# A change to a kernel

A Trainium2 kernel in raw Bass. Each change is traced through the code before it is run; then its result is given, and at the end why.

## The inputs

From the reference program:

~~~python
D_MODEL = 1024
BATCH = 1
SEQ = 1024
DEPTH = 1
DEC_BATCH = 1
DEC_SEQ = 32
PAST_LEN = 128
CHUNK = 64
Q_BLOCK = 128
T_BLOCK = 256
N_MEM = 256
EPS = 1e-6
NEG_INF = -1e30
MLA_HEADS = 8
MLA_Q_LORA = 384
MLA_KV_LORA = 256
MLA_NOPE = 64
MLA_ROPE = 32
MLA_V = 64
ROPE_THETA = 10000.0
MLA_SCALE = (MLA_NOPE + MLA_ROPE) ** -0.5
DIFF_HEADS = 8
DIFF_DH = 32
DIFF_V = 2 * DIFF_DH
DIFF_SCALE = DIFF_DH ** -0.5
MEM_HEADS = 4
MEM_DH = 128
MEM_SCALE = MEM_DH ** -0.5
PEER_HEADS = 8
PEER_NKEYS = 128
PEER_EXPERTS = PEER_NKEYS * PEER_NKEYS
PEER_DKEY = 256
PEER_HALF = PEER_DKEY // 2
PEER_TOPK = 16
BR_A = MLA_HEADS * MLA_V
BR_B = DIFF_HEADS * DIFF_V
BR_M = MEM_HEADS * MEM_DH
IN_SIZES = (MLA_Q_LORA, MLA_KV_LORA, MLA_ROPE, DIFF_HEADS * 2 * DIFF_DH, DIFF_HEADS * 2 * DIFF_DH, BR_B, BR_M)
IN_WIDTH = MLA_Q_LORA + MLA_KV_LORA + MLA_ROPE + 3 * DIFF_HEADS * 2 * DIFF_DH + BR_M
kernel_name = "streaming_hybrid_mla_diffattn_peer_step"
~~~

The reference program's inputs, by name, type and shape:

~~~text
x_prompt: float32 [1, 1024, 1024]
x_sample: float32 [1, 32, 1024]
cache_mla_ckv: float32 [1, 1, 128, 256]
cache_mla_krope: float32 [1, 1, 128, 32]
cache_diff_k: float32 [1, 1, 128, 8, 64]
cache_diff_v: float32 [1, 1, 128, 8, 64]
cache_mem_k: float32 [1, 1, 256, 4, 128]
cache_mem_v: float32 [1, 1, 256, 4, 128]
mem_prompt: float32 [1, 256, 1024]
norm_mix: float32 [1, 1024]
w_in: float32 [1, 1024, 2720]
mla_q_norm: float32 [1, 384]
w_uq: float32 [1, 384, 768]
mla_kv_norm: float32 [1, 256]
w_uk: float32 [1, 256, 512]
w_uv: float32 [1, 256, 512]
diff_lq1: float32 [1, 32]
diff_lk1: float32 [1, 32]
diff_lq2: float32 [1, 32]
diff_lk2: float32 [1, 32]
diff_subln: float32 [1, 64]
norm_mem: float32 [1, 1024]
w_mem_kv: float32 [1, 1024, 1024]
w_br_a: float32 [1, 512, 1024]
w_br_b: float32 [1, 512, 1024]
w_br_m: float32 [1, 512, 1024]
w_gate: float32 [1, 1024, 3072]
b_gate: float32 [1, 3072]
w_o: float32 [1, 1024, 1024]
norm_ffn: float32 [1, 1024]
peer_wq: float32 [1, 1024, 2048]
peer_subkeys: float32 [1, 8, 2, 128, 128]
peer_u: float32 [1, 16384, 1024]
peer_v: float32 [1, 16384, 1024]
norm_final: float32 [1024]
~~~

## The kernel

This version passes the check below. Parts that the changes do not touch are left out, as marked.

~~~python
# ... lines 1 to 4 stand in the diff
from concourse import mybir
F32 = mybir.dt.float32
I32 = mybir.dt.int32
U32 = mybir.dt.uint32
ALU = mybir.AluOpType
ACT = mybir.ActivationFunctionType
AX = mybir.AxisListType.X
P = 128
D = 1024
DC = D // P
SEQ, DEC, PAST = 1024, 32, 128
TOK = SEQ + DEC
TILES = -(-TOK // P)
ROWS = TILES * P
PAD_ROWS = ROWS + 2 * P
CACHE = ROWS
KEYS = ROWS + PAST
MEM = 256
EPS = 1e-6
# ... lines 24 to 29 stand in the diff
MEM_HEADS, MDH = 4, 128
MLA_SCALE = QK ** -0.5
DIFF_SCALE = DDH ** -0.5
MEM_SCALE = MDH ** -0.5
CHUNK = 64
TOPK = 16
KEY_TILES = SEQ // P
SAMPLE = KEY_TILES
# ... lines 38 to 47 stand in the diff
HALF_BR = BR // 2
A_CHUNKS = [(Z_CQ, Q_LORA), (Z_KV, KV_LORA + ROPE)]
A_CHUNKS += [(lo + HALF_BR * i, HALF_BR) for lo in (Z_DQ, Z_MQ, Z_DK, Z_DV) for i in range(2)]
class Span:
    def __init__(self, i, tiles, place):
        self.i, self.tiles, self.nt, self.place = i, list(tiles), len(tiles), place
        self.sample = SAMPLE in tiles
        self.prompt = self.nt - self.sample
        self.rows = [min(P, TOK - t * P) for t in tiles]
        self.lo, self.n, self.width = place * P, sum(self.rows), self.nt * P
        self.keys = (max(t for t in tiles if t < SAMPLE) + 1) * P
        self.cols = slice(self.lo, self.lo + self.width)
    def own(self, k):
        return slice(self.tiles[k] * P, (self.tiles[k] + 1) * P)
RUNS = ((0, 1), (2, 3, 4, SAMPLE), (5, 6, 7))
SPANS = [Span(i, run, sum(len(r) for r in RUNS[:i])) for i, run in enumerate(RUNS)]
ORDER = [t for run in RUNS for t in run]
STAGES = [(sp.i, name) for sp in SPANS for name in ("inputs", "memory", "attend", "merge", "out", "score")
          if name != "memory" or sp.i == 0]
# ... lines 67 to 72 stand in the diff
class InputsOrder:
    def __init__(self, sp):
        nt = sp.nt
# ... lines 76 to 84 left out
        at = self.units.index(("dk", 2 * nt - 1)) + 1
        self.units[at:at] = [("dkturn", i) for i in range(nt)]
        mm = [(name, i) for i in range(nt) for name in ("cq", "kv")]
        turn = [("h", 2 * i + j) for i in range(nt) for j in range(2)]
# ... lines 89 to 100 left out
        self.turn = {key: n for n, key in enumerate(turn)}
# ... lines 102 to 105 left out
        self.turns, self.mms = len(turn), len(mm)
# ... lines 107 to 114 left out
class AttendOrder:
    BLOCKS = 4
    def __init__(self, sp):
        self.nt, self.jobs, self.slots = sp.nt, [], []
        for g in range(PAIRS):
            for kind, heads in (("mla", 2), ("diff", 2), ("mem", 1)):
                for u in range(heads):
                    for t in sp.tiles:
                        keys = MEM if kind == "mem" else (t + 1) * P if t < KEY_TILES else SAMPLE_KEYS
                        self.jobs.append((g, kind, u, t, keys, len(self.slots)))
# ... lines 125 to 131 stand in the diff
                self.turn[j] = self.turns
                self.turns += self.groups(j)
# ... lines 134 to 142 left out
    def slots_of(self, j):
        return 2 if self.jobs[j][1] == "diff" else 1
A_OF = [InputsOrder(sp) for sp in SPANS]
C_OF = [AttendOrder(sp) for sp in SPANS]
UNITS = 2 * BRANCHES
D_UNITS = (DC // 2) * UNITS
# ... lines 149 to 155 stand in the diff
BLOCK = 2 * TOPK
V_LAG = 48
STEPS = U_SLOTS + V_LAG + 4
AHEAD = 1
GOAL = 24 + 4 * TOPK
QUADS = BLOCK // 4
GROUP = [(at, t, h) for at, t in enumerate(ORDER) for h in range(2 if t == SAMPLE else HEADS)]
FIRST = [next(n for n, g in enumerate(GROUP) if g[0] == at) for at in range(TILES)] + [GROUPS_ALL]
# ... lines 164 to 166 left out
    return next(sp for sp in SPANS if t in sp.tiles)
def tile_end(at):
    return FIRST[at + 1] * TOPK - 1 + V_LAG
class Kernel:
    def __init__(self, nc, ctx, a, s):
        self.nc, self.a, self.s, self.ctx = nc, a, s, ctx
        self.memory()
        self.semaphores()
# ... lines 175 to 181 stand in the diff
        self.ident = keep("ident", [P, P])
# ... lines 183 to 188 stand in the diff
        self.g_o, self.neg_lam = keep("g_o", [P, VD]), keep("neg_lam", [P, 1])
        self.lam_sum, self.lam_exp, self.subln = keep("lam_sum", [P, 2]), keep("lam_exp", [P, 2]), keep("subln", [P, VD])
        self.A, self.C, self.D, self.E, self.F = [], [], [], [], []
        with ExitStack() as ctx:
# ... lines 193 to 202 stand in the diff
                    self.A.append(self.inputs_memory(ctx, sp, sb))
            with ExitStack() as outer:
# ... lines 205 to 213 stand in the diff
                    self.E.append(self.out_memory(inner, sp, sb))
                with ExitStack() as inner:
                    self.F.append(self.score_memory(inner, sp, sb, first))
                self.E[-1]["h2T"] = self.F[-1]["h2T"] = h2T
        def psum(name, cols):
            return self.ctx.enter_context(nc.psum_tensor(name, [P, cols], F32))
        self.ps_s = [psum(f"scores{i}", D) for i in range(2)]
# ... lines 221 to 226 stand in the diff
        m["w_uq"] = sb(ctx, f"A_w_uq{i}", [P, Q_LORA // P, HEADS * QK])
        m["w_uk"], m["w_uv"] = (sb(ctx, f"A_w_{n}{i}", [P, KV_LORA // P, BR]) for n in ("uk", "uv"))
# ... lines 229 to 232 left out
        m["ms"], m["root"], m["rs"] = (sb(ctx, f"A_{n}{i}", [P, 3 * nt]) for n in ("ms", "root", "rs"))
# ... lines 234 to 242 left out
        m["flat"] = [sb(ctx, f"A_flat{i}_{k}", [P, 512]) for k in range(2)]
        m["q_sb"], m["k_sb"] = sb(ctx, f"A_q_sb{i}", [P, HEADS, QK]), sb(ctx, f"A_k_sb{i}", [P, HEADS, QK])
        m["kT"], m["qT"] = sb(ctx, f"A_kT{i}", [P, HEADS, P]), sb(ctx, f"A_qT{i}", [P, HEADS, P])
# ... lines 246 to 250 left out
        for name, shape in (("w_kv", [P, DC, 2 * BR]),
                            ("g_mem", [P, D]), ("cmk", [P, 2, BR]), ("cdk", [P, BR]), ("ckv", [P, KV_LORA]), ("ckr", [P, ROPE]),
                            ("sub", [P, 2 * HEADS, P]), ("mem", [P, 2, D]), ("mn", [P, 2, D]), ("ms", [P, 2]), ("root", [P, 2]),
                            ("rs", [P, 2]), ("memT", [P, 2, DC, P]), ("ckvT", [P, KV_LORA]), ("cmkT", [P, MEM_HEADS, MEM]),
                            ("mkT", [P, MEM_HEADS, MEM]), ("cdkT", [P, 4, P]), ("subT", [P, 2 * HEADS, P]), ("k_sb", [P, HEADS, QK]),
                            ("v_sb", [P, BR]), ("kT", [P, HEADS, P]), ("mk", [P, 2, BR]), ("mv", [P, 2, BR])):
            m[name] = sb(ctx, f"B_{name}", shape)
        return m
    def attend_memory(self, ctx, sp, sb):
# ... lines 260 to 266 stand in the diff
        m["q_diff"], m["k_diff"] = sb(ctx, f"C_q_diff{i}", [P, sp.width]), sb(ctx, f"C_k_diff{i}", [P, kw])
# ... lines 268 to 270 left out
        top = max(sp.keys, MEM)
        m["probs"] = [sb(ctx, f"C_probs{i}_{k}", [P, top]) for k in range(6)]
# ... lines 273 to 298 stand in the diff
        m["w_q"] = [first[0], sb(ctx, f"F_w_q{i}_1", [P, DC, QUERY])]
        m["skT"] = [first[1][:, 0:2, 0:P], sb(ctx, f"F_skT{i}_1", [P, 2, P])]
        m["qT"] = [sb(ctx, f"F_qT{i}_{k}", [P, 2, sp.n]) for k in range(2)]
# ... lines 302 to 327 left out
        self.ms, self.root, self.rs = keep("G_ms", [P, 1]), keep("G_root", [P, 1]), keep("G_rs", [P, 1])
    def semaphores(self):
        nc = self.nc
        def sem(name):
# ... lines 332 to 337 stand in the diff
            sem(n) for n in ("iota_done", "dist_done", "dist_cut", "lam_summed", "lam_exped"))
        self.a_x, self.a_w, self.a_up, self.a_g = two("a_x"), two("a_w"), sem("a_up"), sem("a_g")
        self.a_squares, self.a_roots, self.a_normed = sem("a_squares"), sem("a_roots"), sem("a_normed")
# ... lines 341 to 344 left out
        self.a_k_out, self.a_q_out, self.a_dkT_out = sem("a_k_out"), sem("a_q_out"), sem("a_dkT_out")
# ... lines 346 to 349 left out
        self.b_keys, self.b_stored = sem("b_keys"), sem("b_stored")
        self.c_mla, self.c_vmla, self.c_diff, self.c_mem = two("c_mla"), sem("c_vmla"), sem("c_diff"), sem("c_mem")
# ... lines 352 to 359 stand in the diff
            sem(n) for n in ("e_projected", "e_added", "e_squares", "e_roots"))
        self.e_normed, self.e_turned, self.e_turn_out = sem("e_normed"), sem("e_turned"), sem("e_turn_out")
# ... lines 362 to 379 left out
        self.c_slot0 = sums([len(o.slots) for o in C_OF])
        self.c_job0 = sums([len(o.jobs) for o in C_OF])
        self.c_mix0 = sums([o.mixed[-1] for o in C_OF])
        self.c_turn0 = sums([o.turns for o in C_OF])
# ... lines 384 to 393 left out
        for sp in SPANS:
# ... lines 395 to 409 left out
        for sp in SPANS:
# ... lines 411 to 429 left out
        for _ in dense:
# ... lines 431 to 435 left out
        for _ in steps:
# ... lines 437 to 439 left out
        for sp in SPANS:
# ... lines 441 to 448 left out
        at = AT[i, name]
# ... lines 450 to 456 left out
    def pool(self, pool):
# ... lines 458 to 461 left out
        pool.affine_select(out=ident[:, :], in_=ident[:, :], compare_op=ALU.not_equal, fill=1.0, base=0,
                           pattern=[[-1, P]], channel_multiplier=1).then_inc(self.made, 1)
# ... lines 464 to 470 left out
        pool.iota(steps, pattern=[[1, D]], base=P - D, channel_multiplier=-1).then_inc(self.iota_done, 1)
# ... lines 472 to 477 stand in the diff
        for k in range(U_SLOTS + V_LAG):
# ... lines 479 to 487 left out
            if v >= 0:
# ... lines 489 to 491 left out
                if v >= SLOTS_G and v % 4 == 0:
# ... lines 493 to 498 stand in the diff
    def load_x(self, eng, sp, t):
# ... lines 500 to 502 left out
    def load_w_in(self, eng, sp, c):
        lo, n = A_CHUNKS[c]
# ... lines 505 to 515 left out
    def inputs_sp(self, eng, sp):
        m, o, a, s, i, nt = self.A[sp.i], A_OF[sp.i], self.a, self.s, sp.i, sp.nt
# ... lines 518 to 536 left out
        eng.wait_ge(self.a_turn_out, self.a_turn0[i] + 2 * nt)
# ... lines 538 to 543 stand in the diff
            n = o.mm[key]
            eng.wait_ge(self.a_act, self.a_act0[i] + o.taken[n])
        for name, u in o.units:
            own = sp.own(u // 2 if name in ("dk", "dv") else u % nt)
# ... lines 548 to 551 left out
            elif name == "ups":
                taken(("v", u))
# ... lines 554 to 562 stand in the diff
                eng.dma_start(s[name + "T"][u, :, sp.cols], m["flat"][k % 2][:, 0:sp.width]).then_inc(self.a_flat_out[k % 2], 16)
# ... lines 564 to 572 left out
            else:
                turned(("dkT", u))
# ... lines 575 to 580 stand in the diff
        eng.wait_ge(self.a_k_out, 16 * done)
        eng.wait_ge(self.a_q_out, 16 * done)
# ... lines 583 to 587 left out
        m, o, i, nt = self.A[sp.i], A_OF[sp.i], sp.i, sp.nt
# ... lines 589 to 670 left out
    def inputs_act(self, act, sp):
        m, o, i, nt = self.A[sp.i], A_OF[sp.i], sp.i, sp.nt
# ... lines 673 to 688 left out
        def take(key, dst, width, scale=1.0):
            n = o.mm[key]
            act.wait_ge(self.a_mm, self.a_mm0[i] + n + 1)
            src = self.ps_m[n % 4][:, 0:width]
            if len(dst.shape) == 3:
                src = src.rearrange("p (h d) -> p h d", d=dst.shape[2])
            act.activation(dst, src, ACT.Copy, scale=scale).then_inc(self.a_act, 1)
# ... lines 696 to 703 left out
        for name, u in o.units:
# ... lines 705 to 721 left out
            elif name in ("dq", "mq"):
# ... lines 723 to 729 stand in the diff
                    act.wait_ge(self.a_row_out, 32 * done0 + 16 * nt)
# ... lines 731 to 738 left out
        m, o, i, nt = self.A[sp.i], A_OF[sp.i], sp.i, sp.nt
# ... lines 740 to 754 left out
            dve.scalar_tensor_tensor(out=xn[:, :], in0=x[:, :], scalar=m["rs"][:, t:t + 1], in1=m["g_mix"][:, :],
                                     op0=ALU.mult, op1=ALU.mult).then_inc(self.a_normed, 1)
# ... lines 757 to 799 left out
                dve.scalar_tensor_tensor(out=kv[:, 0:KV_LORA], in0=kv[:, 0:KV_LORA], scalar=m["rs"][:, 2 * nt + u:2 * nt + u + 1],
                                         in1=self.g_kv[:, :], op0=ALU.mult, op1=ALU.mult)
# ... lines 802 to 832 left out
    def memory_sp(self, eng, sp):
# ... lines 834 to 836 left out
        cache = slice(CACHE, CACHE + PAST)
        eng.wait_ge(self.b_turn_out, 3)
        eng.dma_start(s["mkT"][1].rearrange("h p n -> p h n"), m["cmkT"][:, :, :]).then_inc(self.b_stored, 16)
        eng.dma_start(s["dkT"].rearrange("c p n -> p c n")[:, :, cache], m["cdkT"][:, :, :]).then_inc(self.b_stored, 16)
# ... lines 841 to 847 stand in the diff
        eng.wait_ge(self.b_turn_out, 16)
        eng.dma_start(s["mkT"][0].rearrange("h p n -> p h n"), m["mkT"][:, :, :]).then_inc(self.b_stored, 16)
# ... lines 850 to 856 left out
        def turn(blocks, top=P):
# ... lines 858 to 908 left out
        def copy(dst, width, top=P):
# ... lines 910 to 931 left out
    def memory_dve(self, dve, sp):
# ... lines 933 to 954 left out
            dve.tensor_copy(dst, self.ps_m[(n + 1) % 4]).then_inc(self.b_mm_out, 1)
# ... lines 956 to 964 stand in the diff
        def tiles(src):
            return src.rearrange("(t p) n -> p t n", p=P)
        def load_keys(buf, top, src, c, signal):
            parts = [(0, 0, sp.keys)] + [(sp.keys, CACHE, PAST), (sp.keys + PAST, SEQ, DEC)] * sp.sample
            for lo, src_lo, n in parts:
                eng.dma_start(buf[0:top, lo:lo + n], src[c, :, src_lo:src_lo + n]).then_inc(signal, 16)
        def load_values(buf, rows, cache, g, signal):
            cols = slice(g * P, (g + 1) * P)
# ... lines 973 to 979 left out
        for g in range(PAIRS):
            done = self.c_job0[i] + (g - 1) * o.n
# ... lines 982 to 989 stand in the diff
            if g:
                eng.wait_ge(self.c_weighed, done + o.last["diff"] + 1)
# ... lines 992 to 997 left out
            for k, v in enumerate((s["mv"], a["cache_mem_v"])[0:o.mems]):
                eng.dma_start(m["k_mem"][:, k, :], s["mkT"][k, g, :, :]).then_inc(self.c_mem, 16)
                eng.dma_start(m["v_mem"][:, k, :, :], tiles(v)[:, :, g * P:(g + 1) * P]).then_inc(self.c_mem, 16)
# ... lines 1001 to 1014 stand in the diff
            if at < 0:
# ... lines 1016 to 1020 left out
        def scores(j):
            g, kind, u, t, keys, slot = jobs[j]
# ... lines 1023 to 1030 left out
            lo = 0 if t < SAMPLE else sp.keys
            for k in range(o.slots_of(j)):
                free_slot(slot + k)
            for c in range(0, keys, 512):
# ... lines 1035 to 1041 stand in the diff
                    else:
                        lhs, rhs = m["q_mem"][:, q], m["k_mem"][:, int(t == SAMPLE), :]
# ... lines 1044 to 1061 left out
        def weigh(j):
            g, kind, u, t, keys, _ = jobs[j]
# ... lines 1064 to 1070 stand in the diff
                if kind == "mem":
                    v = m["v_mem"][:, int(t == SAMPLE), b, :]
# ... lines 1073 to 1079 stand in the diff
            at = o.o_turn[g]
            for kind in ("mla", "diff", "mem"):
# ... lines 1082 to 1106 left out
            yield
# ... lines 1108 to 1117 stand in the diff
            act.wait_ge(self.c_maxed, self.c_job0[i] + j + 1)
            for k in range(o.slots_of(j)):
                col, at = 2 * (j % 4) + k, slot + k
# ... lines 1121 to 1126 stand in the diff
            if j >= 2:
                act.wait_ge(self.c_weighed, self.c_job0[i] + j - 1)
            for n, c in enumerate(range(0, keys, o.BLOCKS * P)):
                act.wait_ge(self.c_turned, self.c_turn0[i] + o.turn[j] + n + 1)
                full = min(keys, c + o.BLOCKS * P) // P * P - c
                src = ps_t[(o.turn[j] + n) % banks]
                if full:
                    last = act.activation(m["pT"][j % 2][:, c:c + full], src[:, 0:full], ACT.Copy)
                if (keys - c) % P and keys - c < o.BLOCKS * P:
# ... lines 1136 to 1158 stand in the diff
            if j + 2 < len(jobs):
                exp(j + 2)
            k = j - o.last["diff"] - 2
            if k >= 0 and k % o.n == 0:
                act.wait_ge(self.c_squares, PAIRS * i + k // o.n + 1)
                act.activation(m["o_root"][:, :], m["o_ms"][:, :], ACT.Sqrt).then_inc(self.c_roots, 1)
# ... lines 1165 to 1228 stand in the diff
            dve.drain()
            dve.tensor_scalar(m["o_ms"][:, :], o_rs[:, :], 1.0 / VD, EPS, ALU.mult, ALU.add).then_inc(self.c_squares, 1)
        def norm_o(g):
# ... lines 1232 to 1234 left out
            n = 2 * nt
# ... lines 1236 to 1264 stand in the diff
    def merge_sp(self, eng, sp):
# ... lines 1266 to 1278 stand in the diff
        m, a, cols = self.D[sp.i], self.a, slice(2 * P * g, 2 * P * (g + 1))
# ... lines 1280 to 1285 left out
    def merge_pe(self, pe, sp):
# ... lines 1287 to 1289 left out
        for unit in range(D_UNITS):
# ... lines 1291 to 1298 left out
                pe.wait_ge(self.d_gated, D_UNITS * i + unit - 1)
# ... lines 1300 to 1306 stand in the diff
            yield
# ... lines 1308 to 1338 left out
    def load_w_o(self, eng, m, chunks):
        for c in chunks:
            eng.dma_start(m["w_o"][c][:, :], self.a["w_o"][c * P:(c + 1) * P, :]).then_inc(self.e_w[c], 16)
# ... lines 1342 to 1348 stand in the diff
            r = sp.rows[t]
            own = slice(sp.tiles[t] * P, sp.tiles[t] * P + r)
# ... lines 1351 to 1365 left out
        m, i, nt = self.E[sp.i], sp.i, sp.nt
# ... lines 1367 to 1395 left out
        m, i, nt = self.E[sp.i], sp.i, sp.nt
# ... lines 1397 to 1408 left out
        m, i, nt = self.E[sp.i], sp.i, sp.nt
# ... lines 1410 to 1427 left out
            dve.scalar_tensor_tensor(out=h2[0:r, :], in0=x1[0:r, :], scalar=m["rs"][0:r, p:p + 1], in1=m["g_ffn"][0:r, :],
                                     op0=ALU.mult, op1=ALU.mult).then_inc(self.e_normed, 1)
# ... lines 1430 to 1432 left out
        m, s, i, nt = self.F[sp.i], self.s, sp.i, sp.nt
# ... lines 1434 to 1461 left out
        m, i, nt, n = self.F[sp.i], sp.i, sp.nt, sp.n
# ... lines 1463 to 1488 left out
        m, i, nt, n = self.F[sp.i], sp.i, sp.nt, sp.n
# ... lines 1490 to 1500 left out
        m, i, nt = self.F[sp.i], sp.i, sp.nt
# ... lines 1502 to 1515 left out
        flat, flat_rest = (b[:, :, :].rearrange("p a b -> p (a b)") for b in (self.cand, self.cand_rest))
# ... lines 1517 to 1575 left out
        cols = slice(TOPK * (n % 2), TOPK * (n % 2 + 1))
# ... lines 1577 to 1639 left out
        _, t, h = GROUP[m]
        sp = span_of(t)
        per = 16 * (1 + sp.sample)
        last = 4 * h + 3 if t == SAMPLE else h
# ... lines 1644 to 1650 left out
        sp = span_of(t)
# ... lines 1652 to 1669 left out
        for lo, row in self.rows_of(t):
# ... lines 1671 to 1673 left out
        for lo, row in self.rows_of(ORDER[at]):
# ... lines 1675 to 1680 left out
        z, first = self.zw[b % 2], 4 if GROUP[2 * b][1] == SAMPLE else 0
# ... lines 1682 to 1686 left out
        src = self.wT[b % 2][:, :].rearrange("p (g i) -> p g i", i=QUADS)
# ... lines 1688 to 1725 left out
        for _ in range(AHEAD):
# ... lines 1727 to 1732 left out
    def weigh_rows(self, pe, quad):
        b, i = divmod(quad, QUADS)
        at = GROUP[2 * b][0]
        first, last_of = 2 * b == FIRST[at] and i == 0, 2 * b + 2 == FIRST[at + 1] and i == QUADS - 1
# ... lines 1737 to 1743 left out
        for half in range(2):
            cols = slice(512 * half, 512 * (half + 1))
            for c in range(4):
                lo = (c * QUADS + i) * 32
# ... lines 1748 to 1750 left out
def idle(eng, n):
    for _ in range(n):
# ... lines 1753 to 1761 stand in the diff
        k = Kernel(nc, ctx, a, s)
        block = ctx.enter_context(nc.Block())
        @block.gpsimd
        def _(pool):
            k.pool(pool)
        @block.sync
        def _(sp):
# ... lines 1769 to 1786 left out
    inv = (1.0 / (np.float32(10000.0) ** (np.arange(half, dtype=np.float32) / np.float32(half)))).astype(np.float32)
# ... lines 1788 to 1794 left out
    def take(name, array):
        arrays[f"in_{name}"] = array
        a[name] = nc.dram_tensor(f"in_{name}", array.shape, F32, kind="ExternalInput").ap()
# ... lines 1798 to 1815 left out
    outs = {name: nc.dram_tensor(f"out_{name}", shape, F32, kind="ExternalOutput").ap() for name, shape in
            (("y", (P + TOK, D)), ("ckv", (ROWS, KV_LORA)), ("krope", (ROWS, ROPE)), ("dk", (ROWS, BR)), ("dv", (ROWS, BR)),
             ("mk", (MEM, BR)), ("mv", (MEM, BR)))}
# ... lines 1819 to 1829 left out
~~~

## The check

Each version is built for the chip and then run in the instruction-level simulator with its race detector on. The run must end, and the outputs must be finite and agree with the reference within bounds. A version can fail by a data race, a semaphore race, a deadlock, NaN or inf, wrong values, a read of memory that it has not written, or a refusal by the build. The simulator fills memory that was never written with NaN and refuses most reads of bytes that still belong to an earlier tile. The race detector takes semaphore waits and drains, with what follows from them, as order. Queue order serves between TensorE's matmuls and transposes, except in the row-tile case below; on another engine it does not order a compute instruction's write after an earlier compute instruction's read, whatever the distance. It also counts as data races, when nothing orders them, two engines on one PSUM bank and 32-partition quadrant, reads included; two matmuls from different row tiles of one tiling mode into one bank and quadrant; and two Pool instructions in which different Q7 cores both read or both write the same 16 partitions, the cores being counted from each operand's start partition. A wait on an engine's compute instruction covers its earlier compute instructions. Most reads of SBUF or PSUM bytes last written under another tensor's name are refused, padding included.

## Change 1, to the kernel above

~~~diff
--- before.py
+++ after.py
@@ -1,4 +1,5 @@
 import itertools
+import math
 from contextlib import ExitStack
 import numpy as np
 import concourse.bass as bass
@@ -24,6 +25,7 @@
 HEADS = 8
 NOPE, ROPE, VD = 64, 32, 64
 QK = NOPE + ROPE
+MASKED = QK + SEQ // P
 Q_LORA, KV_LORA = 384, 256
 BR = 512
 DDH = 32
@@ -38,10 +40,10 @@
 SAMPLE_KEYS = PAST + DEC
 LAM_INIT = 0.8 - 0.6
 PAIRS = HEADS // 2
-ALIBI_STEP = 2.0 ** (-8.0 * 2 / HEADS)
 BRANCHES = 3
 QUERY = 2 * P
 LOWEST = -3.0e38
+HIGHEST = 3.0e38
 Z_CQ, Z_KV = 0, Q_LORA
 Z_DQ = Q_LORA + KV_LORA + ROPE
 Z_DK, Z_DV, Z_MQ = Z_DQ + BR, Z_DQ + 2 * BR, Z_DQ + 3 * BR
@@ -67,6 +69,8 @@
 AT = {stage: i for i, stage in enumerate(STAGES)}
 def sums(counts):
     return [sum(counts[:i]) for i in range(len(counts))]
+def slope(h):
+    return 2.0 ** (-8.0 * (h + 1) / HEADS)
 def reach(eng, sem, value, base=0):
     if value > 0:
         eng.wait_ge(sem, base + value)
@@ -125,7 +129,8 @@
                         self.slots += [kind] * (2 if kind == "diff" else 1)
         self.n = len(self.jobs) // PAIRS
         self.last = {k: max(i for i, j in enumerate(self.jobs[:self.n]) if j[1] == k) for k in ("mla", "diff", "mem")}
-        self.o_groups = -(-sp.nt // self.BLOCKS)
+        self.o_groups = 1
+        assert sp.nt <= self.BLOCKS
         self.turn, self.o_turn, self.turns = {}, {}, 0
         for j in range(len(self.jobs) + 2):
             if j < len(self.jobs):
@@ -149,7 +154,6 @@
 O_WIDTH = {"mla": VD, "diff": VD, "mem": MDH}
 W_O_HEAD = 3
 W_O_EARLY = 416
-BELOW_W_O = 23400
 SLOTS_G = 8
 GROUPS_ALL = KEY_TILES * HEADS + 2
 U_SLOTS = GROUPS_ALL * TOPK
@@ -175,7 +179,11 @@
         self.counts()
     def memory(self):
         nc = self.nc
+        self.top = 0
         def sb(ctx, name, shape, dt=F32):
+            n = math.prod(shape[1:])
+            self.top += n
+            ctx.callback(self.leave, n)
             return ctx.enter_context(nc.sbuf_tensor(name, shape, dt))
         def keep(name, shape, dt=F32):
             return sb(self.ctx, name, shape, dt)
@@ -183,6 +191,7 @@
         self.masks = keep("masks", [P, 8])
         self.ranks = keep("ranks", [P, TOPK])
         self.dist = keep("dist", [P, D])
+        self.q_scale = keep("q_scale", [P, PAIRS])
         self.cs = keep("cs", [P, TILES, ROPE])
         self.g_q, self.g_kv = keep("g_q", [P, Q_LORA]), keep("g_kv", [P, KV_LORA])
         self.b_gate = keep("b_gate", [P, BRANCHES, DC])
@@ -193,10 +202,9 @@
             self.A.append(self.inputs_memory(ctx, SPANS[0], sb))
             self.lam_in, self.lam_junk = sb(ctx, "lam_in", [P, 4, DDH]), sb(ctx, "lam_junk", [P, 2, DDH])
             self.B = self.memory_memory(ctx, sb)
+            self.k_mask = self.B["subT"][0:KEY_TILES, :, :].rearrange("p b n -> p (b n)")[:, 0:KEYS]
+            self.q_mask = self.B["memT"][0:KEY_TILES, :, :, :].rearrange("p k c n -> p (k c n)")[:, 0:ROWS]
         self.experts_memory(keep)
-        with ExitStack() as ctx:
-            sb(ctx, "below_w_o", [P, BELOW_W_O])
-            self.w_o_head = [sb(ctx, f"E_w_o_head{k}", [P, D]) for k in range(W_O_HEAD)]
         for sp in SPANS:
             if sp.i:
                 with ExitStack() as ctx:
@@ -205,9 +213,11 @@
                 first = sb(outer, f"DF_w{sp.i}", [P, DC, 2 * P]), sb(outer, f"DF_w_br{sp.i}", [P, 4, 2 * P])
                 with ExitStack() as ctx:
                     self.C.append(self.attend_memory(ctx, sp, sb))
+                    above_attend = self.top
                 mergedT = sb(outer, f"mergedT{sp.i}", [P, DC, sp.n])
                 with ExitStack() as inner:
-                    self.D.append(self.merge_memory(inner, sp, sb, first))
+                    self.D.append(self.merge_memory(inner, sp, sb, first, above_attend))
+                    self.C[-1]["oT"] = self.D[-1]["oT"]
                 self.D[-1]["mergedT"] = mergedT
                 h2T = sb(outer, f"h2T{sp.i}", [P, DC, sp.n])
                 with ExitStack() as inner:
@@ -221,6 +231,11 @@
         self.ps_t, self.ps_o, self.ps_y = psum("turn", 512), psum("o", 512), psum("y_sum", D)
         self.ps_m = [self.ps_s[i // 2][:, 512 * (i % 2):512 * (i % 2 + 1)] for i in range(4)]
         self.ps_2 = [self.ps_t[:, :], self.ps_o[:, :]]
+    def leave(self, n):
+        self.top -= n
+    def pad(self, ctx, name, top, sb):
+        if top > self.top:
+            sb(ctx, name, [P, top - self.top])
     def inputs_memory(self, ctx, sp, sb):
         m, i, nt = {}, sp.i, sp.nt
         m["hT"] = sb(ctx, f"A_hT{i}", [P, DC, sp.width])
@@ -260,7 +275,6 @@
         m, i, nt = {}, sp.i, sp.nt
         kw = sp.keys + (SAMPLE_KEYS if sp.sample else 0)
         vt = sp.keys // P + (2 if sp.sample else 0)
-        m["bias"] = [sb(ctx, f"C_bias{i}_{u}", [P, D]) for u in range(2)]
         m["q_mla"] = [sb(ctx, f"C_q_mla{i}_{u}", [P, sp.width]) for u in range(2)]
         m["k_mla"] = [sb(ctx, f"C_k_mla{i}_{u}", [P, kw]) for u in range(2)]
         m["v_mla"] = sb(ctx, f"C_v_mla{i}", [P, vt, P])
@@ -273,26 +287,33 @@
         m["pT"] = [sb(ctx, f"C_pT{i}_{k}", [P, max(top, 2 * P)]) for k in range(2)]
         m["o"] = {k: sb(ctx, f"C_o_{k}{i}", [P, nt, P]) for k in ("mla", "diff", "mem")}
         m["o_sq"] = sb(ctx, f"C_o_sq{i}", [P, nt * 2, VD])
-        m["oT"] = {k: sb(ctx, f"C_oT_{k}{i}", [P, nt, P]) for k in ("mla", "diff", "mem")}
         m["o_ms"], m["o_root"], m["o_rs"] = (sb(ctx, f"C_{n}{i}", [P, 2 * nt]) for n in ("o_ms", "o_root", "o_rs"))
-        for n in ("top", "ntop", "sums", "inv", "coef"):
+        for n in ("ntop", "sums", "inv", "coef"):
             m[n] = sb(ctx, f"C_{n}{i}", [P, 8])
         return m
-    def merge_memory(self, ctx, sp, sb, first):
+    def merge_memory(self, ctx, sp, sb, first, above_attend):
         m, i = {}, sp.i
-        m["hT"], m["oT"] = sb(ctx, f"D_hT{i}", [P, DC, sp.n]), sb(ctx, f"D_oT{i}", [P, BRANCHES * 4, sp.n])
+        m["hT"] = sb(ctx, f"D_hT{i}", [P, DC, sp.n])
         m["w_gate"] = [first[0]] + [sb(ctx, f"D_w_gate{i}_{b}", [P, DC, 2 * P]) for b in range(1, BRANCHES)]
         m["w_br"] = [first[1]] + [sb(ctx, f"D_w_br{i}_{b}", [P, 4, 2 * P]) for b in range(1, BRANCHES)]
         m["gate"] = [sb(ctx, f"D_gate{i}_{k}", [P, sp.n]) for k in range(2)]
         m["part"], m["acc"] = sb(ctx, f"D_part{i}", [P, sp.n]), [sb(ctx, f"D_acc{i}_{k}", [P, sp.n]) for k in range(2)]
+        m["w_o_at"] = self.top
+        m["w_o"] = [sb(ctx, f"DE_w_o{i}_{c}", [P, D]) for c in range(W_O_HEAD if sp.n <= W_O_EARLY else 0)]
+        self.pad(ctx, f"D_below_oT{i}", above_attend, sb)
+        m["oT"] = sb(ctx, f"CD_oT{i}", [P, BRANCHES * 4, sp.n])
         return m
     def out_memory(self, ctx, sp, sb):
         m, i = {}, sp.i
-        m["w_o"] = self.w_o_head + [sb(ctx, f"E_w_o{i}_{c}", [P, D]) for c in range(W_O_HEAD, DC)]
+        head, at = self.D[i]["w_o"], self.D[i]["w_o_at"]
+        m["w_o"] = head + [sb(ctx, f"E_w_o{i}_{c}", [P, D]) for c in range(len(head), DC)]
         m["g_ffn"] = sb(ctx, f"E_g_ffn{i}", [P, D])
+        m["ms"], m["root"], m["rs"] = (sb(ctx, f"E_{n}{i}", [P, 2]) for n in ("ms", "root", "rs"))
+        if head:
+            assert self.top <= at, (self.top, at)
+            self.pad(ctx, f"E_over_w_o{i}", at + len(head) * D, sb)
         for n in ("x1", "h2"):
             m[n] = [sb(ctx, f"E_{n}{i}_{k}", [P, D]) for k in range(2)]
-        m["ms"], m["root"], m["rs"] = (sb(ctx, f"E_{n}{i}", [P, 2]) for n in ("ms", "root", "rs"))
         return m
     def score_memory(self, ctx, sp, sb, first):
         m, i = {}, sp.i
@@ -332,6 +353,8 @@
             return nc.alloc_semaphore(name=name)
         def two(name):
             return [sem(f"{name}{i}") for i in range(2)]
+        self.q_scaled, self.masks_zeroed, self.masks_cut, self.masks_out = (
+            sem(n) for n in ("q_scaled", "masks_zeroed", "masks_cut", "masks_out"))
         self.made, self.consts_in, self.opened = sem("made"), sem("consts_in"), sem("opened")
         self.pe_left, self.act_left, self.dve_left = sem("pe_left"), sem("act_left"), sem("dve_left")
         self.iota_done, self.dist_done, self.dist_cut, self.lam_summed, self.lam_exped = (
@@ -352,8 +375,8 @@
         self.c_scored, self.c_maxed, self.c_shifted, self.c_exped = (sem(n) for n in ("c_scored", "c_maxed", "c_shifted", "c_exped"))
         self.c_mixed, self.c_turned, self.c_turn_out = sem("c_mixed"), sem("c_turned"), sem("c_turn_out")
         self.c_weighed, self.c_taken = sem("c_weighed"), sem("c_taken")
-        self.c_squares, self.c_roots, self.c_normed, self.c_oT_out = (sem(n) for n in ("c_squares", "c_roots", "c_normed", "c_oT_out"))
-        self.d_h, self.d_o, self.d_w = sem("d_h"), sem("d_o"), [sem(f"d_w{b}") for b in range(BRANCHES)]
+        self.c_inverse, self.c_squares, self.c_roots, self.c_normed = (sem(n) for n in ("c_inverse", "c_squares", "c_roots", "c_normed"))
+        self.d_h, self.d_w = sem("d_h"), [sem(f"d_w{b}") for b in range(BRANCHES)]
         self.d_projected, self.d_opened, self.d_gated = sem("d_projected"), sem("d_opened"), sem("d_gated")
         self.e_w, self.e_g, self.e_x, self.e_out = [sem(f"e_w{c}") for c in range(DC)], sem("e_g"), two("e_x"), two("e_out")
         self.e_projected, self.e_added, self.e_squares, self.e_roots = (
@@ -472,6 +495,11 @@
         pool.wait_ge(self.iota_done, 1)
         pool.iota(self.ranks[:, :], pattern=[[1, TOPK]], base=0, channel_multiplier=0,
                   allow_small_or_imprecise_dtypes=True).then_inc(self.made, 1)
+        for u, top in ((1, P), (0, P // 2)):
+            for g in range(PAIRS):
+                pool.memset(self.q_scale[0:top, g:g + 1], -DIFF_SCALE / slope(2 * g + u)).then_inc(self.q_scaled, 1)
+            pool.wait_ge(self.q_scaled, PAIRS * (2 - u))
+        self.chunk_masks(pool)
         self.enter(pool, 0, "merge")
         for z in self.zw:
             pool.memset(z[:, :], 0.0).then_inc(self.zeroed, 1)
@@ -493,6 +521,20 @@
                     pool.wait_ge(self.weighed, (v - SLOTS_G) // 4 + 1)
                 j = QUADS * (m % 4) + m // 4
                 self.gather(pool, self.v_rows[v % SLOTS_G], self.a["peer_v"], self.idxT[b % 3][:, j:j + 1], self.v_in[v % SLOTS_G])
+    def chunk_masks(self, pool):
+        pool.memset(self.k_mask, -1e30).then_inc(self.masks_zeroed, 1)
+        pool.memset(self.q_mask, 0.0).then_inc(self.masks_zeroed, 1)
+        pool.wait_ge(self.masks_zeroed, 2)
+        pool.affine_select(out=self.k_mask, in_=self.k_mask, compare_op=ALU.is_ge, fill=0.0, base=-CHUNK,
+                           pattern=[[1, KEYS]], channel_multiplier=-P).then_inc(self.masks_cut, 1)
+        pool.wait_ge(self.masks_cut, 1)
+        pool.affine_select(out=self.k_mask, in_=self.k_mask, compare_op=ALU.is_ge, fill=0.0, base=P - 1,
+                           pattern=[[-1, KEYS]], channel_multiplier=P).then_inc(self.masks_cut, 1)
+        for at, t in enumerate(ORDER):
+            if t < KEY_TILES:
+                rows = self.q_mask[:, at * P:at * P + CHUNK]
+                pool.affine_select(out=rows, in_=rows, compare_op=ALU.not_equal, fill=1.0, base=-t,
+                                   pattern=[[0, CHUNK]], channel_multiplier=1).then_inc(self.masks_cut, 1)
     def gather(self, pool, buf, table, rows, signal):
         pool.indirect_dma_start(out=buf[:, :], out_offset=None, in_=table,
                                 in_offset=bass.IndirectOffsetOnAxis(ap=rows, axis=0)).then_inc(signal, 16)
@@ -538,6 +580,10 @@
         eng.dma_start(s["hT"].rearrange("c p n -> p c n")[:, :, sp.cols], m["hT"][:, :, :]).then_inc(self.a_h_out, 16)
         if i == 0:
             self.memory_loads(eng)
+            eng.wait_ge(self.masks_cut, 2 + KEY_TILES)
+            for h in range(HEADS):
+                eng.dma_start(s["kT"][h, QK:MASKED, :], self.k_mask).then_inc(self.masks_out, 16)
+                eng.dma_start(s["qT"][h, QK:MASKED, :], self.q_mask).then_inc(self.masks_out, 16)
         def turned(key):
             eng.wait_ge(self.a_turn_out, self.a_turn0[i] + o.turn[key] + 1)
         def taken(key):
@@ -554,9 +600,9 @@
                 eng.dma_start(s["vm"][own, :], m["v_sb"][:, :]).then_inc(self.a_v_out, 16)
             elif name == "heads":
                 turned(("kT", 2 * u + 1))
-                eng.dma_start(s["kT"].rearrange("c p n -> p c n")[:, :, own], m["kT"][0:QK, :, :]).then_inc(self.a_k_out, 16)
+                eng.dma_start(s["kT"].rearrange("c p n -> p c n")[0:QK, :, own], m["kT"][0:QK, :, :]).then_inc(self.a_k_out, 16)
                 turned(("qT", 2 * u + 1))
-                eng.dma_start(s["qT"].rearrange("c p n -> p c n")[:, :, sp.lo + u * P:sp.lo + (u + 1) * P], m["qT"][0:QK, :, :]).then_inc(self.a_q_out, 16)
+                eng.dma_start(s["qT"].rearrange("c p n -> p c n")[0:QK, :, sp.lo + u * P:sp.lo + (u + 1) * P], m["qT"][0:QK, :, :]).then_inc(self.a_q_out, 16)
             elif name in ("dq", "mq"):
                 taken((name, u))
                 k = (4 if name == "mq" else 0) + u
@@ -575,6 +621,8 @@
                 eng.dma_start(s["dkT"].rearrange("c p n -> p c n")[:, :, own], m["dkT"][:, :, :]).then_inc(self.a_dkT_out, 16)
             yield
         done = self.nt0[i] + nt
+        if i == 0:
+            eng.wait_ge(self.masks_out, 32 * HEADS)
         eng.wait_ge(self.a_h_out, 16 * (i + 1))
         eng.wait_ge(self.a_kv_out, 32 * done)
         eng.wait_ge(self.a_v_out, 16 * done)
@@ -723,7 +771,9 @@
                 k = (4 if name == "mq" else 0) + u
                 if k >= 2:
                     act.wait_ge(self.a_flat_out[k % 2], 64 * i + 16 * (k // 2))
-                take((name, u), m["flat"][k % 2][:, 0:sp.width], sp.width, DIFF_SCALE if name == "dq" else MEM_SCALE)
+                if name == "dq" and i == 0 and u == 0:
+                    act.wait_ge(self.q_scaled, 2 * PAIRS)
+                take((name, u), m["flat"][k % 2][:, 0:sp.width], sp.width, self.q_scale[:, u:u + 1] if name == "dq" else MEM_SCALE)
             elif name in ("dk", "dv"):
                 t, half = divmod(u, 2)
                 if name == "dv" and half == 0:
@@ -841,7 +891,7 @@
         eng.wait_ge(self.b_mm_out, 2)
         eng.dma_start(s["vm"][cache, :], m["v_sb"][:, :]).then_inc(self.b_stored, 16)
         eng.wait_ge(self.b_turn_out, 14)
-        eng.dma_start(s["kT"].rearrange("c p n -> p c n")[:, :, cache], m["kT"][0:QK, :, :]).then_inc(self.b_stored, 16)
+        eng.dma_start(s["kT"].rearrange("c p n -> p c n")[0:QK, :, cache], m["kT"][0:QK, :, :]).then_inc(self.b_stored, 16)
         eng.wait_ge(self.b_mm_out, 6)
         eng.dma_start(s["mk"].rearrange(two, p=P), m["mk"][:, :, :]).then_inc(self.b_stored, 16)
         eng.dma_start(s["mv"].rearrange(two, p=P), m["mv"][:, :, :]).then_inc(self.b_stored, 16)
@@ -956,9 +1006,8 @@
         dve.drain().then_inc(self.dve_left, 1)
         yield
     def banks(self, sp):
-        if sp.i:
-            return [self.ps_t[:, :]], [self.ps_o[:, :]]
-        return [self.ps_t[:, :], self.ps_y[:, 0:512]], [self.ps_o[:, :], self.ps_y[:, 512:D]]
+        turn = [self.ps_t[:, :]] if sp.i else [self.ps_t[:, :], self.ps_y[:, 0:512], self.ps_y[:, 512:D]]
+        return turn, [self.ps_o[:, k * P:(k + 1) * P] for k in range(4)]
     def attend_sp(self, eng, sp):
         m, o, a, s, i = self.C[sp.i], C_OF[sp.i], self.a, self.s, sp.i
         self.open_stage(eng, i, "attend")
@@ -982,8 +1031,8 @@
             for u in range(2):
                 if g:
                     scored(g - 1, u)
-                eng.dma_start(m["q_mla"][u][0:QK, :], s["qT"][2 * g + u, :, sp.cols]).then_inc(self.c_mla[u], 16)
-                load_keys(m["k_mla"][u], QK, s["kT"], 2 * g + u, self.c_mla[u])
+                eng.dma_start(m["q_mla"][u][0:MASKED, :], s["qT"][2 * g + u, :, sp.cols]).then_inc(self.c_mla[u], 16)
+                load_keys(m["k_mla"][u], MASKED, s["kT"], 2 * g + u, self.c_mla[u])
             if g:
                 eng.wait_ge(self.c_weighed, done + o.last["mla"] + 1)
             load_values(m["v_mla"], s["vm"], s["vm"][CACHE:CACHE + PAST, :], g, self.c_vmla)
@@ -1001,14 +1050,13 @@
             for _ in range(2 * o.n):
                 yield
         self.load_merge(eng, sp, 0, 0)
-        eng.wait_ge(self.c_oT_out, 48 * PAIRS * (i + 1))
         yield
         yield
     def attend_pe(self, pe, sp):
         m, o, i, nt = self.C[sp.i], C_OF[sp.i], sp.i, sp.nt
         ident, jobs = self.ident, o.jobs
         ps_t, ps_o = self.banks(sp)
-        banks = len(ps_t)
+        banks, outs = len(ps_t), len(ps_o)
         self.enter(pe, i, "attend")
         def free_slot(at):
             at -= 2
@@ -1035,7 +1083,7 @@
                 n = min(512, keys - c)
                 for k in range(o.slots_of(j)):
                     if kind == "mla":
-                        lhs, rhs = m["q_mla"][u][0:QK, q], m["k_mla"][u][0:QK, lo + c:lo + c + n]
+                        lhs, rhs = m["q_mla"][u][0:MASKED, q], m["k_mla"][u][0:MASKED, lo + c:lo + c + n]
                     elif kind == "diff":
                         part = slice(DDH * (2 * u + k), DDH * (2 * u + k + 1))
                         lhs, rhs = m["q_diff"][part, q], m["k_diff"][part, lo + c:lo + c + n]
@@ -1064,7 +1112,7 @@
             if j % o.n == 0:
                 pe.wait_ge(self.c_vmla, self.c_vmla0[i] + (g + 1) * o.k_in)
             pe.wait_ge(self.c_turn_out, self.c_turn0[i] + o.turn[j] + o.groups(j))
-            reach(pe, self.c_taken, j - banks + 1, self.c_job0[i])
+            reach(pe, self.c_taken, j - outs + 1, self.c_job0[i])
             blocks = -(-keys // P)
             for b in range(blocks):
                 w = min(P, keys - b * P)
@@ -1073,7 +1121,7 @@
                 else:
                     tile = b if t < SAMPLE else sp.keys // P + b
                     v = m["v_" + kind][0:w, tile, VD * u:VD * (u + 1)]
-                last = pe.matmul(ps_o[j % banks][:, 0:O_WIDTH[kind]], m["pT"][j % 2][0:w, b * P:(b + 1) * P], v,
+                last = pe.matmul(ps_o[j % outs][:, 0:O_WIDTH[kind]], m["pT"][j % 2][0:w, b * P:(b + 1) * P], v,
                                  start=(b == 0), stop=(b == blocks - 1))
             last.then_inc(self.c_weighed, 1)
         def turn_o(g):
@@ -1108,10 +1156,10 @@
         turn_o(PAIRS - 1)
         pe.drain().then_inc(self.pe_left, 1)
     def attend_act(self, act, sp):
-        m, o, i, s, nt = self.C[sp.i], C_OF[sp.i], sp.i, self.s, sp.nt
+        m, o, i = self.C[sp.i], C_OF[sp.i], sp.i
         jobs = o.jobs
-        ps_t, _ = self.banks(sp)
-        banks = len(ps_t)
+        ps_t, ps_o = self.banks(sp)
+        banks, outs = len(ps_t), len(ps_o)
         self.enter(act, i, "attend")
         def exp(j):
             _, kind, _, _, keys, slot = jobs[j]
@@ -1121,6 +1169,7 @@
                 probs = m["probs"][at % 6]
                 src = probs if kind == "diff" else self.ps_s[at % 2]
                 act.activation(probs[:, 0:keys], src[:, 0:keys], ACT.Exp, bias=m["ntop"][:, col:col + 1],
+                               scale=-1.0 if kind == "diff" else 1.0,
                                accum_out=m["sums"][:, col:col + 1]).then_inc(self.c_exped, 1)
         def copy(j):
             keys = jobs[j][4]
@@ -1136,23 +1185,25 @@
                     w = (keys - c) % P
                     last = act.activation(m["pT"][j % 2][0:w, c + full:c + full + P], src[0:w, full:full + P], ACT.Copy)
                 last.then_inc(self.c_turn_out, 1)
+        def take_o(j):
+            g, kind, u, t, _, _ = jobs[j]
+            if g and j % o.n == 0:
+                act.wait_ge(self.c_turned, self.c_turn0[i] + o.o_turn[g - 1] + 3 * o.o_groups)
+            act.wait_ge(self.c_weighed, self.c_job0[i] + j + 1)
+            act.wait_ge(self.c_inverse, self.c_job0[i] + j + 1)
+            col, lo, w = 2 * (j % 4), 0 if kind == "mem" else VD * u, O_WIDTH[kind]
+            act.activation(m["o"][kind][:, sp.tiles.index(t), lo:lo + w], ps_o[j % outs][:, 0:w], ACT.Copy,
+                           scale=m["inv"][:, col:col + 1]).then_inc(self.c_taken, 1)
         def copy_o(g):
-            if g:
-                act.wait_ge(self.c_oT_out, 48 * (PAIRS * i + g))
             at = o.o_turn[g]
             for n, kind in enumerate(("mla", "diff", "mem")):
-                for c in range(o.o_groups):
-                    act.wait_ge(self.c_turned, self.c_turn0[i] + at + 1)
-                    k = min(o.BLOCKS, nt - o.BLOCKS * c)
-                    act.activation(m["oT"][kind][:, o.BLOCKS * c:o.BLOCKS * c + k, :].rearrange("p t n -> p (t n)"),
-                                   ps_t[at % banks][:, 0:k * P], ACT.Copy).then_inc(self.c_turn_out, 1)
-                    at += 1
-                act.wait_ge(self.c_turn_out, self.c_turn0[i] + at)
-                act.dma_start(s["oT"][g + PAIRS * n, :, sp.cols],
-                              m["oT"][kind][:, :, :].rearrange("p t n -> p (t n)")).then_inc(self.c_oT_out, 16)
+                act.wait_ge(self.c_turned, self.c_turn0[i] + at + n + 1)
+                act.activation(m["oT"][:, g + PAIRS * n, :], ps_t[(at + n) % banks][:, 0:sp.n], ACT.Copy).then_inc(self.c_turn_out, 1)
         exp(0)
         exp(1)
         for j in range(len(jobs) + 1):
+            if j >= 2:
+                take_o(j - 2)
             if j < len(jobs):
                 copy(j)
             yield
@@ -1165,64 +1216,46 @@
             if j % o.n == 1 and j > o.n:
                 copy_o(j // o.n - 1)
             yield
+        take_o(len(jobs) - 1)
         copy_o(PAIRS - 1)
         act.drain().then_inc(self.act_left, 1)
     def attend_dve(self, dve, sp):
         m, o, i, nt = self.C[sp.i], C_OF[sp.i], sp.i, sp.nt
         jobs = o.jobs
-        _, ps_o = self.banks(sp)
-        banks = len(ps_o)
         self.enter(dve, i, "attend")
         def maximum(j):
-            _, kind, u, t, keys, slot = jobs[j]
+            g, kind, u, t, keys, slot = jobs[j]
             col = 2 * (j % 4)
             dve.wait_ge(self.c_scored, self.c_slot0[i] + slot + 1)
             if kind == "diff":
+                lo = D - P - t * P if t < KEY_TILES else D - P - PAST
                 for k in range(2):
                     if k:
                         dve.wait_ge(self.c_scored, self.c_slot0[i] + slot + 2)
-                    lo = D - P - t * P if t < KEY_TILES else D - P - PAST
                     dve.tensor_tensor_reduce(out=m["probs"][(slot + k) % 6][:, 0:keys], in0=self.ps_s[(slot + k) % 2][:, 0:keys],
-                                             in1=m["bias"][u][:, lo:lo + keys], scale=1.0, scalar=-3.0e38,
-                                             op0=ALU.add, op1=ALU.max, accum_out=m["top"][:, col + k:col + k + 1]).then_inc(self.c_shifted, 1)
-                dve.drain()
-                dve.tensor_scalar(m["ntop"][:, col:col + 2], m["top"][:, col:col + 2], -1.0, None, ALU.mult).then_inc(self.c_maxed, 1)
+                                             in1=self.dist[:, lo:lo + keys], scale=slope(2 * g + u), scalar=HIGHEST,
+                                             op0=ALU.add, op1=ALU.min, accum_out=m["ntop"][:, col + k:col + k + 1]).then_inc(self.c_shifted, 1)
+                dve.drain().then_inc(self.c_maxed, 1)
                 return
-            src = self.ps_s[slot % 2]
-            if kind == "mla" and t < KEY_TILES:
-                dve.memset(src[0:CHUNK, keys - CHUNK:keys], -1e30)
-                dve.drain()
-            dve.tensor_reduce(m["ntop"][:, col:col + 1], src[:, 0:keys], AX, ALU.max, negate=True).then_inc(self.c_maxed, 1)
+            dve.tensor_reduce(m["ntop"][:, col:col + 1], self.ps_s[slot % 2][:, 0:keys], AX, ALU.max, negate=True).then_inc(self.c_maxed, 1)
         def mix(j):
             _, kind, _, _, keys, slot = jobs[j]
+            col, n = 2 * (j % 4), o.slots_of(j)
+            dve.wait_ge(self.c_exped, self.c_slot0[i] + slot + n)
+            dve.reciprocal(m["inv"][:, col:col + n], m["sums"][:, col:col + n]).then_inc(self.c_inverse, 1)
             if kind != "diff":
                 return
-            col = 2 * (j % 4)
             first, second = m["probs"][slot % 6], m["probs"][(slot + 1) % 6]
-            dve.wait_ge(self.c_exped, self.c_slot0[i] + slot + 2)
-            dve.reciprocal(m["inv"][:, col:col + 2], m["sums"][:, col:col + 2])
             dve.drain()
             dve.tensor_scalar(m["coef"][:, col:col + 1], m["inv"][:, col + 1:col + 2], m["sums"][:, col:col + 1],
                               self.neg_lam[:, 0:1], ALU.mult, ALU.mult)
             dve.drain()
             dve.scalar_tensor_tensor(out=first[:, 0:keys], in0=second[:, 0:keys], scalar=m["coef"][:, col:col + 1],
                                      in1=first[:, 0:keys], op0=ALU.mult, op1=ALU.add).then_inc(self.c_mixed, 1)
-        def take_o(j):
-            g, kind, u, t, _, _ = jobs[j]
-            col = 2 * (j % 4)
-            if g and j % o.n == 0:
-                dve.wait_ge(self.c_turned, self.c_turn0[i] + o.o_turn[g - 1] + 3 * o.o_groups)
-            dve.wait_ge(self.c_weighed, self.c_job0[i] + j + 1)
-            if kind != "diff":
-                dve.reciprocal(m["inv"][:, col:col + 1], m["sums"][:, col:col + 1])
-                dve.drain()
-            lo = 0 if kind == "mem" else VD * u
-            dve.tensor_scalar(m["o"][kind][:, sp.tiles.index(t), lo:lo + O_WIDTH[kind]], ps_o[j % banks][:, 0:O_WIDTH[kind]],
-                              m["inv"][:, col:col + 1], None, ALU.mult).then_inc(self.c_taken, 1)
         heads_view = m["o"]["diff"][:, :, :].rearrange("p t (u v) -> p (t u) v", v=VD)
         o_sq, o_rs = m["o_sq"], m["o_rs"]
-        def square_o():
-            dve.drain()
+        def square_o(g):
+            dve.wait_ge(self.c_taken, self.c_job0[i] + g * o.n + o.last["diff"] + 1)
             dve.tensor_tensor(o_sq[:, :, :], heads_view, heads_view, ALU.mult)
             dve.drain()
             dve.tensor_reduce(o_rs[:, :], o_sq[:, :, :], AX, ALU.add)
@@ -1236,29 +1269,21 @@
             dve.tensor_tensor(o_sq[:, :, :], heads_view, o_rs[:, :].unsqueeze(2).to_broadcast([P, n, VD]), ALU.mult)
             dve.drain()
             dve.tensor_tensor(heads_view, o_sq[:, :, :], self.g_o[:, :].unsqueeze(1).to_broadcast([P, n, VD]), ALU.mult).then_inc(self.c_normed, 1)
-        for u in range(2):
-            dve.tensor_scalar(m["bias"][u][:, :], self.dist[:, :], -(2.0 ** (-8.0 * (u + 1) / HEADS)), None, ALU.mult)
-        dve.drain()
         maximum(0)
         maximum(1)
+        mix(0)
         for j in range(len(jobs) + 1):
             if j + 1 < len(jobs):
                 mix(j + 1)
-            if j >= 2:
-                take_o(j - 2)
             k = j - o.last["diff"] - 2
             if k >= 0 and k % o.n == 0:
-                square_o()
+                square_o(k // o.n)
             if k >= 1 and (k - 1) % o.n == 0:
                 norm_o((k - 1) // o.n)
-            if k >= -1 and (k + 1) % o.n == 0:
-                for u in range(2):
-                    dve.tensor_scalar(m["bias"][u][:, :], m["bias"][u][:, :], ALIBI_STEP, None, ALU.mult)
             yield
             if j + 2 < len(jobs):
                 maximum(j + 2)
             yield
-        take_o(len(jobs) - 1)
         if o.last["diff"] + 2 == o.n:
             norm_o(PAIRS - 1)
         dve.drain().then_inc(self.dve_left, 1)
@@ -1266,13 +1291,12 @@
         m, s, i = self.D[sp.i], self.s, sp.i
         self.open_stage(eng, i, "merge")
         eng.dma_start(m["hT"][:, :, :], s["hT"].rearrange("c p n -> p c n")[:, :, sp.lo:sp.lo + sp.n]).then_inc(self.d_h, 16)
-        eng.dma_start(m["oT"][:, :, :], s["oT"].rearrange("c p n -> p c n")[:, :, sp.lo:sp.lo + sp.n]).then_inc(self.d_o, 16)
         for g in range(DC // 2):
             for b in range(BRANCHES):
                 if g or b:
                     self.load_merge(eng, sp, g, b)
-                if g == 0 and b == BRANCHES - 1 and sp.n <= W_O_EARLY:
-                    self.load_w_o(eng, self.E[i], range(W_O_HEAD))
+                if g == 0 and b == BRANCHES - 1:
+                    self.load_w_o(eng, self.E[i], range(len(m["w_o"])))
                 yield
                 yield
     def load_merge(self, eng, sp, g, b):
@@ -1300,7 +1324,7 @@
             for c in range(DC):
                 pe.matmul(gates[:, 0:n], m["w_gate"][b][:, c, block], m["hT"][:, c, :], start=(c == 0), stop=(c == DC - 1))
             if unit == 0:
-                pe.wait_ge(self.d_o, 16 * (i + 1))
+                pe.wait_ge(self.c_turn_out, self.c_turn0[i] + C_OF[i].turns)
             for c in range(4):
                 last = pe.matmul(branch[:, 0:n], m["w_br"][b][:, c, block], m["oT"][:, 4 * b + c, :], start=(c == 0), stop=(c == 3))
             last.then_inc(self.d_projected, 1)
@@ -1342,7 +1366,7 @@
     def out_sp(self, eng, sp):
         m, a, s, i, nt = self.E[sp.i], self.a, self.s, sp.i, sp.nt
         self.open_stage(eng, i, "out")
-        self.load_w_o(eng, m, range(W_O_HEAD if sp.n <= W_O_EARLY else 0, DC))
+        self.load_w_o(eng, m, range(len(self.D[i]["w_o"]), DC))
         eng.dma_start(m["g_ffn"][:, :], a["norm_ffn"].to_broadcast([P, D])).then_inc(self.e_g, 16)
         def store(t):
             eng.wait_ge(self.e_normed, self.nt0[i] + t + 1)
@@ -1753,9 +1777,9 @@
         yield
 def build(nc, a, outs):
     s = dict(outs)
-    for name, shape in (("hT", (DC, P, ROWS)), ("vm", (KEYS, BR)), ("kT", (HEADS, QK, KEYS)), ("qT", (HEADS, QK, ROWS)),
+    for name, shape in (("hT", (DC, P, ROWS)), ("vm", (KEYS, BR)), ("kT", (HEADS, MASKED, KEYS)), ("qT", (HEADS, MASKED, ROWS)),
                         ("dkT", (4, P, KEYS)), ("dqT", (4, P, ROWS)), ("mqT", (MEM_HEADS, P, ROWS)),
-                        ("mkT", (2, MEM_HEADS, P, MEM)), ("oT", (3 * BR // P, P, ROWS)), ("skT", (2 * HEADS, P, P)),
+                        ("mkT", (2, MEM_HEADS, P, MEM)), ("skT", (2 * HEADS, P, P)),
                         ("x1", (ROWS, D)), ("h2", (ROWS, D)), ("sc", (66, P, 2 * P))):
         s[name] = nc.dram_tensor(f"scratch_{name}", shape, F32, kind="Internal").ap()
     with ExitStack() as ctx:
~~~

### Trace

1. The hunks, in the diff's order.
   - Constants: `MASKED = 104`, `HIGHEST`, `slope(h)`; `ALIBI_STEP` and `BELOW_W_O` go; `o_groups = 1`.
   - Memory: `self.top` counts words; `q_scale` [128,4] is new. `k_mask` and `q_mask` are views of `B_subT` and `B_memT`. The bias tiles, the attend stage's `oT` and `top` go. `oT` is now one tile above both attend and merge. The first three `w_o` tiles move into merge memory.
   - Semaphores: `q_scaled`, `masks_*` and `c_inverse` are added; `c_oT_out` and `d_o` go.
   - Pool: `q_scale` memsets and `chunk_masks`. SP: mask rows go to scratch `kT`/`qT` rows 96 to 103. ACT: dq scale becomes a column of `q_scale`.
   - `banks`: span 0 has three turn banks; every span has four 128-column slots of `ps_o`.
   - PE: contraction over 104 rows; `weigh` uses `j % outs` and waits `j - outs + 1`.
   - ACT: exp scale -1 for diff, `take_o` moved here, `copy_o` writes SBUF `oT` directly. DVE: fused distance and minimum, reciprocals in `mix`.
   - Merge: the `oT` load is removed; PE waits on `c_turn_out`. `w_o` ranges follow the new list.

2. Is `q_scale` right and ordered? Four memsets cover partitions 0 to 127 with slopes of heads 2g+1, then `wait_ge(q_scaled, 4)`. Four more cover 0 to 63 with slopes of heads 2g, then a wait for 8. All start at partition 0, so the Q7 core mapping agrees. ACT waits for 8 before `dq` u=0. Diff head u occupies rows 64u to 64u+63, which matches. Ordered.

3. Do the signs work? Scores are -s/slope. Taking the operation as (in0 + in1) times scale gives -s + slope·dist, whose minimum is the negated maximum. Exp with scale -1 and bias `ntop` gives exp(s - slope·dist - max). The values agree on that reading of `scale`.

4. Are the chunk masks right? The first select keeps -1e30 where x ≥ 128p+64, the second where x ≤ 128p+127. Row p therefore marks the second half of key tile p. Cache and decode columns from 1024 stay 0. `q_mask` gets 1 on row t in the first 64 columns at the place of t. The product adds -1e30 exactly where the old memset wrote. `masks_cut` totals 2+8 = 10, which SP awaits. `masks_out` totals 16·16 = 256 = 32·8. Loads of `[0:104]` read rows that these DMAs and the `[0:QK]` stores write. Whether ACT's later write of `memT` and `subT` is held until `masks_out` depends on the memory stage's opening, which is left out.

5. Is there space? Counting words above the persistent tiles, the old reservation reached 3072 + 23400 = 26472 (the pad plus three `w_o` tiles). Span 1 merge: 3072 + mergedT 3328 + hT 3328 + weights 6144 + gate/part/acc 2080 = 17952. Adding `w_o` 3072 gives 21024, and `oT` 12·416 = 4992 gives 26016. That is below 26472. Span 2 merge: 17280 + 3072 + 4608 = 24960 before the pad below `oT`. The E assert for span 1: 9728 + 5120 + 1024 + 6 = 15878 ≤ 17952. It holds.

6. Are `w_o` and `oT` safe? Early `w_o` loads start in the open merge stage, into bytes below `oT`, and the pad in E leaves them alone. Merge PE waits for all turn copies of the span before reading `oT`. `copy_o` fills `0:sp.n` of each of 12 blocks. This closes.

7. Does `ps_o` hold? It is `psum("o", 512)`: 512 fp32, which is one 2 KiB bank. The new slots `self.ps_o[:, k*P:(k+1)*P]` are four column ranges of that one bank on all 128 partitions. The Trainium skill's PSUM page says that accesses by two engines to one bank and quadrant collide even at disjoint columns. So PE's `weigh(j)` and ACT's `take_o(j-1)` must be ordered by something.

8. What orders `weigh(j)` after earlier takes? `reach(pe, self.c_taken, j - outs + 1, ...)` with outs=4 and j=10 asks for 7 takes, jobs 0 to 6. The wait on `c_turn_out` covers ACT's `copy(10)`. In ACT program order `take_o(8)` comes just before `copy(10)`, so it is covered as well. `take_o(9)` is issued at the head of ACT's iteration 11, after `copy(10)`, and is covered by neither.

9. Could `take_o(9)` instead be ordered after `weigh(10)`? It waits `c_weighed` ≥ 10, which is job 9, and `c_inverse` ≥ 10. Between `copy(10)` and `take_o(9)` ACT has `exp(12)`, which waits `c_maxed` ≥ 13. That reaches back through `maximum(12)` to PE's `scores(12)`. If PE issued `weigh(10)` before `scores(12)`, this chain would order the pair. PE's main loop is left out, so its order has to be derived.

10. The old code settles that order. In spans 1 and 2 it had one `ps_o` bank, so `weigh(10)` waited for 10 takes, including DVE's `take_o(9)`. DVE issued `take_o(9)` in iteration 11, after `maximum(12)` of iteration 10, which waits for `scores(12)`. Had `weigh(10)` stood before `scores(12)` on PE, the passing version would have deadlocked. So `scores(12)` stands before `weigh(10)`, and the chain of step 9 says nothing about `weigh(10)`.

11. Does another wait help? `mix(11)` waits on exps only. `square_o` waits `c_taken`, and `norm_o` follows from roots, once per group. `copy(j)` waits `c_weighed` ≥ j-1, an older job. `copy_o` waits on turns once per group of jobs. For the ordinary `j` in span 0 no edge joins `weigh(j)` with `take_o(j-1)` in either direction. The old `j - banks + 1` wait with one bank was the edge in spans 1 and 2, two real banks kept the pair apart in span 0, and both are gone.

12. First trips in span 0: `weigh(1)` waits for `copy(1)` and for `c_taken` -2, which is no wait. `take_o(0)`, in ACT's iteration 2, waits for `weigh(0)` and for the inverse of job 0. PE writes columns 128 onward of the bank while ACT may read columns 0 to 63. All four quadrants are shared.

13. Remaining places. The turn banks `ps_t` and the halves of `ps_y` are separate banks, and span 0 attends before any expert sums. `inv` columns rotate over four jobs: `mix(j+4)` rewrites a column at DVE iteration j+3. It needs `exp(j+4)`, which ACT issues in iteration j+2 after `take_o(j)`, so this is ordered. `sums` is covered likewise: `exp(j+4)` follows `copy(j+2)` and needs `maximum(j+4)`, which DVE issues after `mix(j+3)`.

14. Weighing: masks, scaling and space closed as far as printed, apart from the unseen memory-stage opening. The shared `ps_o` bank is unordered from the first jobs in span 0, whatever the exact timing. The forecast is a PSUM bank conflict between PE's `weigh` and ACT's `take_o`, reported as a data race.

Verdict before the run: it fails with a data race (chance of passing: 8 in 100).

### Result

The version failed with a data race.

~~~text
PsumBankConflict: PSUM bank conflict (core 0): PE WRITE(o) and the earlier Activation READ(o) both use PSUM bank 5, partitions 0-31, and nothing orders them: the earlier instruction is Activation instruction #71 and engine PE is only synchronized with Activation instructions through #70.
Prior Instruction I-18571 : ACT Activation wait:S[c_inverse]>=1 out=[dt.float32@C_o_mla0_set:[[256, 128], [1, 64]]] in=[dt.float32@o_set:[[512, 128], [1, 64]], 0, dt.float32@C_inv0_set:[[8, 128], [1, 1]], 0] func=ActivationFunctionType.Copy  update:S[c_taken]++1
Current Instruction I-9272 :  PE Matmult wait:S[c_turn_out]>=2 out=[dt.float32@o_set+128:[[512, 128], [1, 64]]] in=[dt.float32@C_v_mla0_set:[[256, 128], [1, 64]], dt.float32@C_pT0_1_set:[[256, 128], [1, 128]]] start_tensor_calc=True stop_tensor_calc=False tile_size=(128, 128) tile_position=(0, 0) 
~~~

## Why change 1 failed

Another version passed the same check. Against the failing version:

~~~diff
--- before.py
+++ after.py
@@ -1006,8 +1006,9 @@
         dve.drain().then_inc(self.dve_left, 1)
         yield
     def banks(self, sp):
-        turn = [self.ps_t[:, :]] if sp.i else [self.ps_t[:, :], self.ps_y[:, 0:512], self.ps_y[:, 512:D]]
-        return turn, [self.ps_o[:, k * P:(k + 1) * P] for k in range(4)]
+        if sp.i:
+            return [self.ps_t[:, :]], [self.ps_o[:, :]]
+        return [self.ps_t[:, :], self.ps_y[:, 0:512]], [self.ps_o[:, :], self.ps_y[:, 512:D]]
     def attend_sp(self, eng, sp):
         m, o, a, s, i = self.C[sp.i], C_OF[sp.i], self.a, self.s, sp.i
         self.open_stage(eng, i, "attend")
~~~

`banks` returns `[self.ps_o[:, k * P:(k + 1) * P] for k in range(4)]`, and `psum("o", 512)` is 512 fp32, a single 2 KiB bank. The four slots are column ranges of that bank.

In span 0 `weigh(1)` waits for `c_turn_out` 2 and calls `reach` with 1 - 4 + 1 = -2, which emits no wait. It then writes `o_set+128`. ACT's `take_o(0)` reads `o_set` columns 0 to 63. ACT issues it at the head of iteration 2, after `copy(1)`, so the `c_turn_out` wait does not cover it. The message names this pair: PE I-9272 against Activation I-18571, #71, with PE synchronized through #70.

The deciding rule is that two engines on one bank and quadrant collide even at disjoint columns. It stands in the check, the message and the Trainium skill's page on PSUM.

The repair restores `banks`. In span 0 `ps_o` and the second half of `ps_y` are separate banks. `weigh(j)` then waits for j - 1 takes, so the latest take on its own bank is done and `take_o(j-1)` is on the other. Spans 1 and 2 get one bank, and `weigh(j)` waits for j takes. This is a cure.

On a chip (not run) overlapping accesses would raise `PSUM_COLLISION` and mostly give the reader wrong data, so the harm is real.

The trace in hindsight. Step 7 decided it: four slots in one bank. Step 12 names the reported pair, `weigh(1)` against `take_o(0)`, and the recount 1 - 4 + 1 = -2 agrees. Step 8's 10 - 4 + 1 = 7, step 5's 26016 and 15878 and step 4's 10 and 256 also recount. 

Step 10 derived PE's order from the old waits, because PE's main loop is left out. Step 5 did not add up the attend stage, which sets the pad below `oT`. Step 4 left open whether ACT's writes to `memT` and `subT` wait for `masks_out`. The passing version differs only in `banks`, so the check finds no fault in that, in the sign reading of step 3, or in the space.

To carry over. When PSUM result buffers become column slices to gain slots, count the banks behind them. When a wait is relaxed by the slot count, every pair of accesses by two engines that share a bank and quadrant must still be ordered by some wait or drain, or by what follows from them.
